# A change to a kernel

A Trainium2 kernel in Tile for eight cores. Each change is traced through the code before it is run; then its result is given, and at the end why.

## The inputs

From the reference program:

~~~python
D_MODEL = 1024
BATCH = 1
SEQ = 512
DEPTH = 2
GRID_W = 64
CTX_LEN = 256
HEAD_DIM = 64
N_HEADS = D_MODEL // HEAD_DIM
A_HEADS = 3 * N_HEADS // 8
A_KV = 2
B_HEADS = N_HEADS // 4
C_HEADS = N_HEADS - A_HEADS - B_HEADS
C_KV = 2
MIX_WIDTH = N_HEADS * HEAD_DIM
WINDOW = 128
A_BLOCK = 128
NA_KH = 8
NA_KW = 16
NA_QCOLS = 16
NA_SLAB = NA_QCOLS + NA_KW
C_BLOCK = 128
FFN_HIDDEN = ((8 * D_MODEL + 3 * 256 - 1) // (3 * 256)) * 256
ROPE_THETA = 10000.0
EPS = 1e-6
NEG_INF = -1e30
_IN_WIDTHS = (A_HEADS * HEAD_DIM, A_KV * HEAD_DIM, A_KV * HEAD_DIM,
              B_HEADS * HEAD_DIM, B_HEADS * HEAD_DIM, B_HEADS * HEAD_DIM,
              C_HEADS * HEAD_DIM, C_KV * HEAD_DIM, C_KV * HEAD_DIM)
IN_WIDTH = sum(_IN_WIDTHS)
IN_SPLIT_POINTS = tuple(int(v) for v in np.cumsum(_IN_WIDTHS)[:-1])
kernel_name = 'hymba_style_diffusion_hybrid_block'
_drawn_inputs = setup_float32
def setup_float32(seed: int = 0) -> dict:
    key = jax.random.key(0)
    ks = jax.random.split(key, 17)
    f32 = jnp.float32
    def nrm(k, shape, s):
        return jax.random.normal(k, shape, f32) * s
    return {
        'x': nrm(ks[0], (BATCH, SEQ, D_MODEL), 1.0),
        'c': nrm(ks[1], (BATCH, D_MODEL), 1.0),
        'ctx': nrm(ks[2], (BATCH, CTX_LEN, D_MODEL), 1.0),
        'c_ctx': nrm(ks[3], (D_MODEL,), 1.0),
        'w_mod': nrm(ks[4], (DEPTH, D_MODEL, 6 * D_MODEL), 0.5 * D_MODEL ** -0.5),
        'b_mod': nrm(ks[5], (DEPTH, 6 * D_MODEL), 0.01),
        'norm_attn': 1.0 + nrm(ks[6], (DEPTH, D_MODEL), 0.01),
        'norm_ffn': 1.0 + nrm(ks[7], (DEPTH, D_MODEL), 0.01),
        'w_in': nrm(ks[8], (DEPTH, D_MODEL, IN_WIDTH), D_MODEL ** -0.5),
        'qk_norm': 1.0 + nrm(ks[9], (DEPTH, 6, HEAD_DIM), 0.01),
        'sink': nrm(ks[10], (DEPTH, A_HEADS), 0.5),
        'rpb': nrm(ks[11], (DEPTH, B_HEADS, 2 * NA_KH - 1, 2 * NA_KW - 1), 0.1),
        'w_out': nrm(ks[12], (DEPTH, MIX_WIDTH, D_MODEL), MIX_WIDTH ** -0.5),
        'w_gate': nrm(ks[13], (DEPTH, D_MODEL, FFN_HIDDEN), D_MODEL ** -0.5),
        'w_up': nrm(ks[14], (DEPTH, D_MODEL, FFN_HIDDEN), D_MODEL ** -0.5),
        'w_down': nrm(ks[15], (DEPTH, FFN_HIDDEN, D_MODEL), FFN_HIDDEN ** -0.5),
    }
def setup_float32(seed=0):
    import zlib
    import numpy as np
    out = dict(_drawn_inputs(seed))
    spreads = {}
    factors = {'b_mod': 4.519, 'norm_attn': 8.0, 'norm_ffn': 8.0, 'qk_norm': 8.0, 'sink': 8.0, 'rpb': 8.0}
    for name, (base, spread) in spreads.items():
        noise = np.random.default_rng([zlib.crc32(name.encode()), seed]).standard_normal(out[name].shape)
        drawn = base * np.exp(spread * noise) if base else spread * noise
        out[name] = __import__('jax').numpy.asarray(drawn.astype(out[name].dtype))
    for name, factor in factors.items():
        out[name] = (out[name] * factor).astype(out[name].dtype)
    return out
def setup_inputs():
    return {k: jnp.asarray(v).astype(jnp.bfloat16) for k, v in setup_float32(0).items()}
~~~

## The kernel

This version passes the check below. Parts that the changes do not touch are left out, as marked.

~~~python
import numpy as np
import ml_dtypes
import concourse.bass as bass
from concourse import mybir
AF = mybir.ActivationFunctionType
OP = mybir.AluOpType
AX = mybir.AxisListType.X
bf = mybir.dt.bfloat16
f16 = mybir.dt.float16
f32 = mybir.dt.float32
f32r = mybir.dt.float32r
ALL = ("core_a", "core_b", "hbm")
# ... lines 13 to 22 left out
def _tables():
    p = np.arange(128)
    d = p % 64
    q = (p // 64) * 64 + 63 - d
    cb = np.zeros((128, 384), np.float32)
    cb[:, 0:128] = np.eye(128)
    cb[:, 128:256] = 1.0
    cb[p, 256 + q] = 1.0
    cf = np.zeros((128, 256), np.float32)
    for m in range(128):
        if m % 64 < 32:
            cf[m + 32, m] = -1.0
        else:
            cf[m - 32, m] = 1.0
    cf[:, 128:256] = (p[:, None] // 64) == (p[None, :] // 64)
    t = np.arange(512)
    inv = 10000.0 ** (-np.arange(16, dtype=np.float32) / 16)
    ang = np.concatenate([(t // 64)[:, None] * inv, (t % 64)[:, None] * inv], -1).astype(np.float32)
    cs = np.zeros((3, 128, 1024), np.float32)
    cs[0, :, :512] = np.cos(ang)[:, d % 32].T
    cs[0, :, 512:] = np.sin(ang)[:, d % 32].T
    cs[1, :, :512] = 1.0
    cs[2] = cs[0]
    c = np.arange(896)
    bb = np.zeros((3, 128, 896), np.float32)
    bb[0] = np.where(np.abs(c[None] - 384 - q[:, None]) <= 128, 0, NEG)
    ws = np.clip(q % 64 - 8, 0, 48)[:, None]
    kc = (c % 64)[None]
    bb[1] = np.where((kc >= ws) & (kc < ws + 16), 0, NEG)
    pc = np.zeros((8, 128, 16), np.float32)
    for r in range(8):
        ty = 0 if r < 3 else (1 if r < 5 else 2)
        for l in range(2):
            pc[r, l * 6 + 2 * ty, l * 2] = 0.125
            pc[r, l * 6 + 2 * ty + 1, l * 2 + 1] = 1.0
            for h in range(2):
                if ty == 0:
                    pc[r, l * 6 + 2 * r + h, 4 + l * 2 + h] = 1.0
                else:
                    pc[r, :, 8 + l * 2 + h] = NEG
        pc[r, :, 12] = 1.0 if ty == 1 else 0.0
    b16 = ml_dtypes.bfloat16
    return cb.astype(b16), np.eye(128).astype(np.float16), cf, cs, bb.astype(b16), pc
def kernel(tc, ins, outs):
    nc = tc.nc
    V, A, T, G = nc.vector, nc.scalar, nc.tensor, nc.gpsimd
    cb_n, i16_n, cf_n, cs_n, bb_n, pc_n = _tables()
    cb_d = nc.inline_tensor(cb_n, "tcb")
    i16_d = nc.inline_tensor(i16_n, "ti16")
    cf_d = nc.inline_tensor(cf_n, "tcf")
    cs_d = nc.inline_tensor(cs_n, "tcs")
    bb_d = nc.inline_tensor(bb_n, "tbb")
    pc_d = nc.inline_tensor(pc_n, "tpc")
    pid = nc.sync.partition_id()
    memo = {}
    def table(vals):
        v = vals[0]
        for i in range(1, 8):
            if vals[i] != vals[i - 1]:
                if i not in memo:
                    memo[i] = pid >= i
                v = memo[i] * (vals[i] - vals[i - 1]) + v
        return v
    Q0 = [0, 128, 256, 640, 768, 1408, 1536, 1664]
    K0 = [384, 384, 448, 896, 1024, 1792, 1792, 1856]
    K1 = [384, 448, 448, 960, 1088, 1792, 1856, 1856]
    V0 = [512, 512, 576, 1152, 1280, 1920, 1920, 1984]
    V1 = [512, 576, 576, 1216, 1344, 1920, 1984, 1984]
    TYPE = [0, 0, 0, 1, 1, 2, 2, 2]
    from contextlib import ExitStack
    with ExitStack() as st:
        st.enter_context(nc.allow_non_contiguous_dma(reason="small tables"))
        P = st.enter_context(tc.sbuf_pool(name="pers", bufs=1))
        W = st.enter_context(tc.sbuf_pool(name="work", bufs=1))
        W2 = st.enter_context(tc.sbuf_pool(name="work2", bufs=2))
        W3 = st.enter_context(tc.sbuf_pool(name="work3", bufs=3))
        W4 = st.enter_context(tc.sbuf_pool(name="work4", bufs=4))
        DR = st.enter_context(tc.tile_pool(name="dram", bufs=1, space=bass.MemoryType.DRAM))
        PS = st.enter_context(tc.psum_pool(name="ps1", bufs=8))
        sync = nc.sync.dma_start
        def bank(dt=f32, n=512):
# ... lines 104 to 140 stand in the diff
            for h in range(2):
                queue(w[:, 4 * h:4 * h + 4, 0:128], src[:, 4 * h:4 * h + 4, bass.ds(table(Q0), 128)])
            for i, tb in enumerate((K0, K1, V0, V1)):
                queue(w[:, :, 128 + 64 * i:192 + 64 * i], src[:, :, bass.ds(table(tb), 64)])
            return w
        pending = []
# ... lines 147 to 168 stand in the diff
        for s, src in ((2, ins["ctx"][0, bass.ds(pid * 32, 32)]), (0, ins["x"][0, bass.ds(pid * 32, 32)]),
                       (1, ins["x"][0, bass.ds(pid * 32 + 256, 32)])):
            queue(xrow[s][:], src)
        def load_out(l):
            w = pt([128, 8, 1024], bf, f"wout{l}", "wout")
            for h in range(8):
                queue(w[:, h, :], ins["w_out"][l, 128 * h:128 * h + 128])
            return w
        def load_ffn(l):
            g = pt([128, 8, 352], bf, f"wg{l}")
            u = pt([128, 8, 352], bf, f"wu{l}")
            for w, n in ((g, "w_gate"), (u, "w_up")):
                for h in range(2):
                    queue(w[:, 4 * h:4 * h + 4], krows(ins[n][l])[:, 4 * h:4 * h + 4])
            d = pt([128, 3, 1024], bf, f"wd{l}")
            for h in range(2):
# ... lines 185 to 190 stand in the diff
        ONES = cb[:, 128:256]
        J = cb[:, 256:384]
        epsc = pt([128, 1], f32, "epsc")
        V.memset(epsc[:], EPS)
        sg = pt([16, 128], f32, "sg")
        cc_ = pt([16, 128], f32, "cclamp")
        V.tensor_scalar(cc_[:], crow[:], -40.0, None, OP.max)
        A.activation(sg[:], cc_[:], AF.Exp, scale=-1.0)
        A.activation(sg[:], sg[:], AF.Ln, bias=1.0)
        A.activation(sg[:], sg[:], AF.Exp, scale=-1.0)
        sc = pt([16, 128], f32, "sc")
        V.tensor_tensor(sc[:], cc_[:], sg[:], OP.mult)
        sch = pt([16, 128], bf, "sch")
        V.tensor_copy(sch[:], sc[:])
        scl = pt([16, 128], bf, "scl")
        V.tensor_tensor(scl[:], sc[:], sch[:], OP.subtract)
        b = bank()
        T.matmul(b[:, 0:16], lhsT=sch[:], rhs=I[0:16, 0:16], start=True, stop=True)
        T.matmul(b[:, 16:32], lhsT=scl[:], rhs=I[0:16, 0:16], start=True, stop=True)
        sc4 = pt([128, 8, 4], bf, "sc4")
        V.tensor_copy(sc4[:].rearrange("p k (c s) -> p c s k", c=2),
                      b[:, 0:32].rearrange("p (c s k) -> p c s k", c=2, s=2))
        def gather(dst, src, ns):
            with tc.collective(replica_groups=GROUPS, shared_outs=[dst], sems=1) as cc:
                inc = cc.remote_dma_broadcast_einops(dst, src, remote_sem=cc.sems[0], repeat="R p f -> S p R f")
                cc.wait_inc(cc.sems[0], inc, acquire=[dst], expected_ns=ns)
        def a2a(dst, src, pat, ns):
            with tc.collective(replica_groups=GROUPS, shared_outs=[dst], sems=1) as cc:
                inc = cc.remote_dma_broadcast_einops(dst, src, remote_sem=cc.sems[0], rearrange=pat)
                cc.wait_inc(cc.sems[0], inc, acquire=[dst], expected_ns=ns)
        vecs = pt([128, 128], f32, "vecs")
        def modulation(w, nj, tag, l, v0, nfeed=0):
            b = bank()
            for j in range(nj):
                for k in range(8):
                    T.matmul(b[:, 4 * j:4 * j + 4], lhsT=w[:, k, j * 128:(j + 1) * 128], rhs=sc4[:, k, :],
                             start=(k == 0), stop=(k == 7))
            m4 = pt([128, nj, 4], f32, f"m4{tag}")
            V.tensor_copy(m4[:], b[:, 0:4 * nj].rearrange("p (j s) -> p j s", j=nj))
            mine = pt([128, nj, 2], f32, f"mmine{tag}")
            V.tensor_tensor(mine[:], m4[:, :, 0:2], m4[:, :, 2:4], OP.add)
# ... lines 232 to 237 stand in the diff
                            allm[:].rearrange("p r (j s) -> p s (r j)", s=2), bv, OP.add)
            for v, off in ((1, 96), (4, 112)):
                if v0 <= v < v0 + nj:
                    gv = vecs[:, off + 8 * l:off + 8 * l + 8].unsqueeze(1).broadcast_to([128, 2, 8])
# ... lines 242 to 262 stand in the diff
                if t:
                    A.activation(jk[:], xa[s][:, t, :], AF.Square, accum_out=ss[:, i:i + 1])
# ... lines 265 to 284 stand in the diff
                    if dd % 2:
# ... lines 286 to 314 stand in the diff
            G.memset(Qz[s][1][0:64, :].bitcast(f32), 0.0)
        Kh = [pt([128, 768], f32r, f"Kh{j}") for j in range(2)]
        KROW = (64, 0)
        for j in range(2):
            G.memset(Kh[j][64 - 64 * j:128 - 64 * j, :].bitcast(f32), 0.0)
            G.memset(Kh[j][KROW[j]:KROW[j] + 1, :].bitcast(f32), 1.0)
        Vt = pt([128, 6, 2, 65], f16, "Vt")
# ... lines 322 to 349 stand in the diff
            sq = W2.tile([128, 8, 32], bf, name="sq")
            A.activation(sq[:], xT[s][:], AF.Square)
            gx = W2.tile([128, 8, 32], f32, name="gx")
            V.tensor_tensor(gx[:], xT[s][:], bc(gain), OP.mult)
            yield
            b = bank()
            for k in range(8):
                T.matmul(b[:, 0:32], lhsT=ONES, rhs=sq[:, k, :], start=(k == 0), stop=(k == 7))
            rs = W2.tile([128, 32], f32, name="rs")
            A.activation(rs[:], b[:, 0:32], AF.Ln, scale=1.0 / 1024, bias=epsc[:, 0:1])
            A.activation(rs[:], rs[:], AF.Exp, scale=-0.5)
            V.tensor_tensor(gx[:], gx[:], rs[:].unsqueeze(1).broadcast_to([128, 8, 32]), OP.mult)
            h = W2.tile([128, 8, 32], f16, name="h")
            V.tensor_tensor(h[:], gx[:], bc(shift), OP.add)
            hg = W4.tile([128, 8, 8, 32], f16, name="hg", tag="hg")
            gather(hg[:].rearrange("p r k t -> p r (k t)"), h[:].rearrange("p k t -> p (k t)"), 3000)
            H[s] = hg
        def rhs_of(hg, k):
            return hg[:, k, :] if len(hg.shape) == 3 else hg[:, :, k, :]
        def proj(l, o, hg, c0):
            for k in range(8):
                T.matmul(o, lhsT=win[l][:, k, c0:c0 + 128], rhs=rhs_of(hg, k), start=(k == 0), stop=(k == 7))
        def qkv(l, s, hg, only_kv=False):
            a0 = 256 if only_kv else 0
            sl = slice(a0, 512)
            b = bank()
            if not only_kv:
                proj(l, b[:, 0:256], hg, 0)
            proj(l, b[:, 256:512], hg, 128)
            sq = W2.tile([128, 512], f32r, name="qsq")
            A.activation(sq[:, sl], b[:, sl], AF.Square)
            tg = W2.tile([128, 512], f32r, name="tg")
            for w in range(1 if only_kv else 0, 2):
                A.activation(tg[:, 256 * w:256 * w + 256], b[:, 256 * w:256 * w + 256], AF.Identity,
                             scale=gq[:, 2 * l + w:2 * l + w + 1])
            bv = bank()
            proj(l, bv[:, 0:256], hg, 256)
            vf = W2.tile([128, 256], f16, name="vf")
            A.copy(vf[:], bv[:, 0:256])
            yield
            b2 = bank()
            T.matmul(b2[:, sl], lhsT=BLK[:], rhs=sq[:, sl], start=True, stop=True)
            rs = W.tile([128, 512], f32, name="qrs")
            A.activation(rs[:, sl], b2[:, sl], AF.Ln, scale=1.0 / 64, bias=epsc[:, 0:1])
            A.activation(rs[:, sl], rs[:, sl], AF.Exp, scale=-0.5)
            y = tg[:].bitcast(f32)
            if s < 2:
                b3 = bank()
                T.matmul(b3[:, sl], lhsT=Rm[:], rhs=tg[:, sl], start=True, stop=True)
                nw = 1 if only_kv else 2
                def r3(ap):
                    return ap.rearrange("p (w t) -> p w t", w=nw)
                def tb(c):
                    return cs[:, c + 256 * s:c + 256 * s + 256].unsqueeze(1).broadcast_to([128, nw, 256])
                t1 = W2.tile([128, 512], f32, name="rt1")
                V.tensor_tensor(r3(t1[:, sl]), r3(y[:, sl]), tb(0), OP.mult)
                t2 = W.tile([128, 512], f32, name="rt2")
# ... lines 407 to 412 stand in the diff
            if not only_kv:
                for j in range(2):
                    p = slice(64 * j, 64 * j + 64)
# ... lines 416 to 425 stand in the diff
            keys = KEYS[s]
            nk = len(keys)
            sk = 2 * l + j
            nm = W2.tile([128, 2, 2], f32, name="nm")
            ng = W2.tile([128, 2], bf, name="ng")
            cbk = bank()
            for t in range(2):
                qs = Qz[s][j][:, 128 * t:128 * t + 128]
                if s < 2:
                    big = bank()
                    o = 384 - 256 * s - 128 * t
                    T.matmul(big[:], lhsT=qs, rhs=Kh[j][:, 0:512], start=True, stop=False)
                    T.matmul(big[:], lhsT=J, rhs=bias[l][:, j, o:o + 512], start=False, stop=True)
                    V.tensor_reduce(nm[:, 0, t:t + 1], big[:], AX, OP.max, negate=True)
                T.matmul(cbk[:, 256 * t:256 * t + 256], lhsT=qs, rhs=Kh[j][:, 512:768], start=True, stop=True)
            V.tensor_reduce(nm[:, 1, :], cbk[:].rearrange("p (t k) -> p t k", t=2), AX, OP.max, negate=True)
            if s < 2:
                V.scalar_tensor_tensor(ng[:], nm[:, 0, :], nsink[:, sk:sk + 1], nm[:, 1, :], OP.min, OP.min)
            else:
                V.tensor_scalar(ng[:], nm[:, 1, :], nsink[:, sk:sk + 1], None, OP.min)
            feed(nm[0:1, 1, 0:1], 2)
            yield
            rb = bank()
            kr = slice(KROW[j], KROW[j] + 1)
            for t in range(2):
                T.matmul(rb[kr, 128 * t:128 * t + 128], lhsT=ng[:, t:t + 1], rhs=I, start=True, stop=True)
            A.copy(Qz[s][j][kr, :], rb[kr, 0:256])
            ps_ = W2.tile([128, 2], f32, name=f"psk{j}")
            A.activation(ps_[:], ng[:], AF.Exp, bias=sink[:, sk:sk + 1])
            pss[s, j] = ps_
            yield
            PT = W3.tile([128, 6, 256], f16, name="PT")
            for k2 in range(nk // 2):
                b = bank()
                for kk in range(2):
                    k = keys[2 * k2 + kk]
                    o = b[:, 256 * kk:256 * kk + 256]
                    T.matmul(o, lhsT=Kh[j][:, 128 * k:128 * k + 128], rhs=Qz[s][j][:], start=True, stop=(k >= 4))
                    if k < 4:
                        for t in range(2):
                            c = 384 - 256 * s - 128 * t + 128 * k
                            T.matmul(o[:, 128 * t:128 * t + 128], lhsT=bias[l][:, j, c:c + 128], rhs=J,
                                     start=False, stop=(t == 1))
                A.activation(PT[:, 2 * k2:2 * k2 + 2, :].rearrange("p a b -> p (a b)"), b[:], AF.Exp)
            PTs[s, j] = PT
        def values(l, s):
            keys = KEYS[s]
            nk = len(keys)
            O = W2.tile([128, 2, 2, 64], f16, name="O")
            b = bank()
            for j in range(2):
                for t in range(2):
                    o = b[:, 65 * (2 * j + t):65 * (2 * j + t) + 65]
                    for ki, k in enumerate(keys):
                        T.matmul(o, lhsT=PTs[s, j][:, ki, 128 * t:128 * t + 128], rhs=Vt[:, k, j, :],
                                 start=(ki == 0), stop=(ki == nk - 1))
            ov = b[:, 0:260].rearrange("p (j t d) -> p j t d", j=2, d=65)
            rc = W2.tile([128, 2, 2], f32, name="rc")
            for j in range(2):
                V.tensor_tensor(rc[:, j, :], ov[:, j, :, 64], pss[s, j][:], OP.add)
            V.reciprocal(rc[:], rc[:])
            for j in range(2):
                V.tensor_tensor(O[:, :, j, :], ov[:, j, :, 0:64], rc[:, j, :].unsqueeze(2).broadcast_to([128, 2, 64]), OP.mult)
            yield
            b = bank(f16, 1024)
            for t in range(2):
                T.transpose(b[:, 128 * t:128 * t + 128], O[:, t].rearrange("p j d -> p (j d)"), i16[:])
            oT = W2.tile([128, 256], f16, name="oT")
            V.tensor_copy(oT[:], b[:, 0:256])
            oA = W2.tile([128, 8, 32], f16, name="oA")
            a2a(oA[:], oT[:], "R p (S f) -> S p R f", 2000)
            oAs[s] = oA
        def out_proj(l, s):
            oA = oAs[s]
            b = bank()
            for k in range(8):
                for r in range(8):
                    T.matmul(b[:, 32 * k:32 * k + 32], lhsT=wout[l][:, r, k * 128:(k + 1) * 128], rhs=oA[:, r, :],
                             start=(r == 0), stop=(r == 7))
            add_residual(l, s, b, 2)
            yield from norm_gather(l, s, 3)
        def add_residual(l, s, b, v):
            t = W2.tile([128, 8, 32], f32, name="go")
            V.tensor_tensor(t[:], b[:, 0:256].rearrange("p (k t) -> p k t", k=8), bc(mvec(l, s, v)), OP.mult)
            V.tensor_tensor(xT[s][:], xT[s][:], t[:], OP.add)
        turn = [0]
        RC = [None] * 3
        def ffn(l, s):
            hg = H[s]
            wg, wu, wd = wffn[l]
            act = W2.tile([128, 3, 256], bf, name="act")
            for m in range(3):
                h = HT[m]
                b = bank()
                for i, w in ((0, wg), (256, wu)):
                    for k in range(8):
                        T.matmul(b[0:h, i:i + 256], lhsT=w[:, k, 128 * m:128 * m + h], rhs=rhs_of(hg, k),
                                 start=(k == 0), stop=(k == 7))
                e = W2.tile([128, 256], f32, name="se")
                gc = W2.tile([128, 256], f32, name="gc")
                V.tensor_scalar(gc[0:h], b[0:h, 0:256], -40.0, None, OP.max)
                A.activation(e[0:h], gc[0:h], AF.Exp, scale=-1.0)
                A.activation(e[0:h], e[0:h], AF.Ln, bias=1.0)
                A.activation(e[0:h], e[0:h], AF.Exp, scale=-1.0)
                gs = W.tile([128, 256], f32, name="gs")
                V.tensor_tensor(gs[0:h], gc[0:h], e[0:h], OP.mult)
                V.tensor_tensor(act[0:h, m, :], b[0:h, 256:512], gs[0:h], OP.mult)
                feed(gs[0:1, 0:1], 2)
                yield
            turn[0] += 1
            part = pt([128, 8, 8, 32], bf, f"part{turn[0]}", f"x{turn[0] % 2}")
            for k2 in range(4):
                b = bank()
                for kk in range(2):
                    k = 2 * k2 + kk
                    for m in range(3):
                        h = HT[m]
                        T.matmul(b[:, 256 * kk:256 * kk + 256], lhsT=wd[0:h, m, k * 128:(k + 1) * 128],
                                 rhs=act[0:h, m, :], start=(m == 0), stop=(m == 2))
                src = b[:].rearrange("p (k r t) -> p r k t", k=2, r=8)
                if k2 % 2:
                    A.copy(part[:, :, 2 * k2:2 * k2 + 2, :], src)
                else:
                    V.tensor_copy(part[:, :, 2 * k2:2 * k2 + 2, :], src)
                if k2 < 3:
                    yield
            rec = pt([128, 8, 256], bf, f"rec{turn[0]}", f"x{2 + turn[0] % 2}")
            a2a(rec[:], part[:].rearrange("p r k t -> p r (k t)"), "R p S f -> S p R f", 3000)
            RC[s] = rec
        def ffn_sum(l, s):
            rec = RC[s]
            b = bank()
            for r in range(8):
                T.matmul(b[:, 0:256], lhsT=I, rhs=rec[:, r, :], start=(r == 0), stop=(r == 7))
            add_residual(l, s, b, 5)
            if l == 0:
                yield from norm_gather(1, s, 0)
                return
            xo = W2.tile([128, 8, 32], bf, name="xo")
            V.tensor_copy(xo[:], xT[s][:])
            yield
            b = bank(bf, 1024)
            for k in range(8):
                T.transpose(b[0:32, 128 * k:128 * k + 128], xo[:, k, :], I)
            yo = W.tile([32, 1024], bf, name="yo")
            V.tensor_copy(yo[:], b[0:32, :])
            ya = pt([32, 8, 1024], bf, f"ya{s}", "wout")
            gather(ya[:], yo[:], 3500)
            sync(out=outs[0][0, 256 * s:256 * s + 256].rearrange("(r p) f -> p r f", p=32), in_=ya[:])
        live = {}
        def go(name, make=None, n=1):
            if name not in live:
                live[name] = make()
            for _ in range(n):
                if next(live[name], "end") == "end":
                    del live[name]
                    return
        def Hd(l, s, j, n=1):
            go(("h", s, j), lambda: head(l, s, j), n)
        def Va(l, s):
            go(("v", s), lambda: values(l, s))
        def Qk(l, s):
            go(("q", s), lambda: qkv(l, s, h0[s] if l == 0 else H[s], l == 1 and s == 2))
        def Op(l, s):
            go(("o", s), lambda: out_proj(l, s))
        def Ff(l, s, n=1):
# ... lines 592 to 624 stand in the diff
            Hd(l, 0, 1)
            mid(1)
            Hd(l, 1, 1)
            Hd(l, 0, 1)
            Hd(l, 1, 0)
            Va(l, 0)
            Hd(l, 1, 0)
            Va(l, 0)
            Hd(l, 1, 1)
            mid(2)
            Hd(l, 1, 1)
            mid(3)
            Va(l, 1)
            mid(4)
# ... lines 639 to 644 stand in the diff
                Op(0, 2)
# ... lines 646 to 657 stand in the diff
        Ff(0, 1)
        Su(0, 2)
        Ff(0, 1)
        Su(0, 0)
        Ff(0, 1, 2)
        Su(0, 0)
        Ff(0, 1, 2)
        feed(xT[0][0:1, 0, 0:1], 99)
# ... lines 666 to 674 stand in the diff
        Op(1, 0)
        Op(1, 1)
        Op(1, 1)
        Ff(1, 0, 7)
        Ff(1, 1, 3)
        Su(1, 0)
        Ff(1, 1, 2)
        Su(1, 0)
        Ff(1, 1, 2)
        Su(1, 1)
        Su(1, 1)
        assert not live, live
~~~

## The check

Each version is built for the chip and then run in the instruction-level simulator with its race detector on. The run must end, and the outputs must be finite and agree with the reference within bounds. A version can fail by a data race, a semaphore race, a deadlock, NaN or inf, wrong values, a read of memory that it has not written, or a refusal by the build. The simulator fills memory that was never written with NaN and refuses most reads of bytes that still belong to an earlier tile. Tile gives a tile its slot at its first write; tiles of one tag take their slots in the order in which the code first writes them, while other ready work may be reordered; a deadlock over slots is found when the kernel is built. The race detector takes semaphore waits and drains, with what follows from them, as order. Queue order serves between TensorE's matmuls and transposes, except in the row-tile case below; on another engine it does not order a compute instruction's write after an earlier compute instruction's read, whatever the distance. It also counts as data races, when nothing orders them, two engines on one PSUM bank and 32-partition quadrant, reads included; two matmuls from different row tiles of one tiling mode into one bank and quadrant; and two Pool instructions in which different Q7 cores both read or both write the same 16 partitions, the cores being counted from each operand's start partition. A wait on an engine's compute instruction covers its earlier compute instructions. Most reads of SBUF or PSUM bytes last written under another tensor's name are refused, padding included.

## Change 1, to the kernel above

~~~diff
--- before.py
+++ after.py
@@ -104,37 +104,39 @@
             return PS.tile([128, n], dt, name="bank", tag="bank")
         def pt(shape, dt, name, tag=None):
             return P.tile(shape, dt, name=name, tag=tag or name)
+        st.enter_context(tc.manual_schedule(engines={
+            mybir.EngineType.PE, mybir.EngineType.DVE, mybir.EngineType.Activation, mybir.EngineType.SP}))
         A.preload_act_table_set("natural_log_exp_and_others")
         def krows(ap):
             return ap.rearrange("(k p) c -> p k c", p=128)
         crow = pt([16, 128], bf, "crow")
         sync(out=crow[0:8, :], in_=ins["c"][0, :].rearrange("(k p) -> k p", p=128))
         nc.scalar.dma_start(out=crow[8:16, :], in_=ins["c_ctx"][:].rearrange("(k p) -> k p", p=128))
-        cb = pt([128, 384], bf, "cb")
-        sync(out=cb[:], in_=cb_d[:, :])
-        i16 = pt([128, 128], f16, "i16")
-        pc = pt([128, 16], f32, "pc")
-        rrow = pt([60, 31], bf, "rrow")
-        wm0 = pt([128, 8, 256], bf, "wm0", "wm0")
-        sync(out=wm0[:], in_=krows(ins["w_mod"][0])[:, :, bass.ds(pid * 256, 256)])
-        xa = [None] * 3
-        sync(out=i16[:], in_=i16_d[:, :])
-        for s, src in ((2, ins["ctx"][0]), (0, ins["x"][0, 0:256]), (1, ins["x"][0, 256:512])):
-            xa[s] = pt([128, 2, 1024], bf, f"xa{s}", f"x{s}")
-            sync(out=xa[s][:], in_=src.rearrange("(t p) d -> p t d", p=128))
-        sync(out=pc[:], in_=pc_d[bass.ds(pid, 1)].rearrange("o p f -> (o p) f"))
-        for l in range(2):
-            sync(out=rrow[30 * l:30 * l + 30, :],
-                 in_=ins["rpb"][l, bass.ds(table([0, 0, 0, 0, 2, 2, 2, 2]), 2)].rearrange("h r j -> (h r) j"))
         brow = pt([96, 128], bf, "brow")
         nc.scalar.dma_start(out=brow[:], in_=ins["b_mod"][:, :].rearrange("l (j p) -> (l j) p", p=128))
         grow = pt([32, 128], bf, "grow")
         nc.scalar.dma_start(out=grow[0:16, :], in_=ins["norm_attn"][:, :].rearrange("l (j p) -> (l j) p", p=128))
         nc.scalar.dma_start(out=grow[16:32, :], in_=ins["norm_ffn"][:, :].rearrange("l (j p) -> (l j) p", p=128))
+        cb = pt([128, 384], bf, "cb")
+        sync(out=cb[:], in_=cb_d[:, :])
+        wm0 = pt([128, 8, 256], bf, "wm0", "wm0")
+        sync(out=wm0[:], in_=krows(ins["w_mod"][0])[:, :, bass.ds(pid * 256, 256)])
+        xa = [None] * 3
+        for s, src in ((2, ins["ctx"][0]), (0, ins["x"][0, 0:256]), (1, ins["x"][0, 256:512])):
+            xa[s] = pt([128, 2, 1024], bf, f"xa{s}", f"x{s}")
+            sync(out=xa[s][:], in_=src.rearrange("(t p) d -> p t d", p=128))
+        i16 = pt([128, 128], f16, "i16")
+        sync(out=i16[:], in_=i16_d[:, :])
+        pc = pt([128, 16], f32, "pc")
+        sync(out=pc[:], in_=pc_d[bass.ds(pid, 1)].rearrange("o p f -> (o p) f"))
         qkrow = pt([12, 64], bf, "qkrow")
-        nc.scalar.dma_start(out=qkrow[:], in_=ins["qk_norm"][:, :, :].rearrange("l j d -> (l j) d"))
+        sync(out=qkrow[:], in_=ins["qk_norm"][:, :, :].rearrange("l j d -> (l j) d"))
         sinkc = pt([12, 1], bf, "sinkc")
-        nc.scalar.dma_start(out=sinkc[:], in_=ins["sink"][:, :].rearrange("l h -> (l h)").unsqueeze(1))
+        sync(out=sinkc[:], in_=ins["sink"][:, :].rearrange("l h -> (l h)").unsqueeze(1))
+        rrow = pt([60, 31], bf, "rrow")
+        for l in range(2):
+            sync(out=rrow[30 * l:30 * l + 30, :],
+                 in_=ins["rpb"][l, bass.ds(table([0, 0, 0, 0, 2, 2, 2, 2]), 2)].rearrange("h r j -> (h r) j"))
         def load_win(l):
             w = pt([128, 8, 384], bf, f"win{l}")
             src = krows(ins["w_in"][l])
@@ -147,22 +149,33 @@
         def queue(dst, src):
             pending.append((dst, src))
         def feed(gate, n=1):
-            for _ in range(n):
-                if pending:
-                    dst, src = pending.pop(0)
+            for i in range(min(n, len(pending))):
+                dst, src = pending.pop(0)
+                if i == 0:
                     e = dst
                     while len(e.shape) > 2:
                         e = e[:, 0]
                     V.tensor_copy(e[0:1, 0:1], gate)
-                    sync(out=dst, in_=src)
+                sync(out=dst, in_=src)
         win = [load_win(0)]
         cf = pt([128, 256], f32, "cf")
         queue(cf[:], cf_d[:, :])
+        zd = DR.tile([60, 128], bf, name="zd")
+        braw = []
+        def load_bias(l):
+            w = pt([128, 29, 64], bf, f"braw{l}", ("braw", "wm0")[l])
+            for up in range(2):
+                base = zd[:]
+                src = bass.AP(base.tensor, base.offset + (30 * l + 1 - up) * 128,
+                              [[1, 64], [128, 29], [1, 64]])
+                queue(w[64 * up:64 * up + 64], src)
+            braw.append(w)
         cs = pt([128, 1024], f32, "cs")
         queue(cs[:], cs_d[bass.ds(table(TYPE), 1)].rearrange("o p f -> (o p) f"))
         wm1 = pt([128, 8, 512], bf, "wm1", "wm")
         for h in range(2):
             queue(wm1[:, 4 * h:4 * h + 4], krows(ins["w_mod"][0])[:, 4 * h:4 * h + 4, bass.ds(pid * 512 + 2048, 512)])
+        load_bias(0)
         bb = pt([128, 896], bf, "bb")
         queue(bb[:], bb_d[bass.ds(table(TYPE), 1)].rearrange("o p f -> (o p) f"))
         xrow = [pt([32, 1024], bf, f"xrow{s}", ("x3", "xr1", "xr2")[s]) for s in range(3)]
@@ -185,6 +198,7 @@
                 queue(d[:, h, :], ins["w_down"][l, 128 * h:128 * h + 128])
             queue(d[0:96, 2, :], ins["w_down"][l, 256:352])
             return g, u, d
+        load_bias(1)
         wout = [load_out(0)]
         wffn = [load_ffn(0)]
         I = cb[:, 0:128]
@@ -232,6 +246,7 @@
             feed(mine[0:1, 0, 0:1], nfeed)
             allm = pt([128, 8, 2 * nj], f32, f"mall{tag}")
             gather(allm[:], mine[:].rearrange("p j s -> p (j s)"), 1000)
+            yield
             mv = pt([128, 2, nj, 8], f32, f"mv{tag}")
             bv = vecs[:, 48 * l + 8 * v0:48 * l + 8 * v0 + 8 * nj].unsqueeze(1).broadcast_to([128, 2, 8 * nj])
             V.tensor_tensor(mv[:].rearrange("p s v d -> p s (v d)"),
@@ -242,21 +257,23 @@
                     V.scalar_tensor_tensor(mv[:, :, v - v0, :], mv[:, :, v - v0, :], 1.0, gv, OP.add, OP.mult)
             for v in range(nj):
                 M[l, v0 + v] = mv[:, :, v, :]
+            yield
         M = {}
         def mvec(l, s, v):
             return M[l, v][:, s // 2, :]
         def bc(ap, n=32):
             return ap.unsqueeze(2).broadcast_to([128, 8, n])
+        mod_a = modulation(wm0, 2, "a", 0, 0, 6)
+        next(mod_a)
         b = bank()
         T.matmul(b[:, 0:96], lhsT=brow[:], rhs=I[0:96, 0:96], start=True, stop=True)
         T.matmul(b[:, 96:128], lhsT=grow[:], rhs=I[0:32, 0:32], start=True, stop=True)
         V.tensor_copy(vecs[:], b[:, 0:128])
-        modulation(wm0, 2, "a", 0, 0, 6)
         ss = pt([128, 6], f32, "ss")
         rf = pt([128, 6], f32, "rf")
         xh = [pt([128, 2, 1024], f16, f"xh{s}", ("wg1", "wu1", "wd1")[s]) for s in range(3)]
         h0 = [None] * 3
-        def stats(s):
+        def square(s):
             for t in range(2):
                 jk = W.tile([128, 1024], bf, name=f"junk{t}")
                 i = 2 * s + t
@@ -265,20 +282,28 @@
                 else:
                     V.tensor_tensor_reduce(jk[:], xa[s][:, t, :], xa[s][:, t, :], 1.0, 0.0, OP.mult, OP.add,
                                            accum_out=ss[:, i:i + 1])
+        def rstd(s):
             c2 = slice(2 * s, 2 * s + 2)
             A.activation(rf[:, c2], ss[:, c2], AF.Ln, scale=1.0 / 1024, bias=epsc[:, 0:1])
             A.activation(rf[:, c2], rf[:, c2], AF.Exp, scale=-0.5)
+        def scale(s):
             for t in range(2):
                 i = 2 * s + t
-                V.tensor_scalar(xh[s][:, t, :], xa[s][:, t, :], rf[:, i:i + 1], None, OP.mult)
-        def first_h(s):
-            h0[s] = W4.tile([128, 8, 256], f16, name=f"h0{s}", tag="hg")
+                (G if t else V).tensor_scalar(xh[s][:, t, :], xa[s][:, t, :], rf[:, i:i + 1], None, OP.mult)
+        hb = {}
+        def flip(s):
+            hb[s] = []
             for d4 in range(2):
                 b = bank(f16, 1024)
                 for dd in range(4):
                     for t in range(2):
                         o = 256 * dd + 128 * t
                         T.transpose(b[:, o:o + 128], xh[s][:, t, 512 * d4 + 128 * dd:512 * d4 + 128 * dd + 128], i16[:])
+                hb[s].append(b)
+        def first_h(s):
+            h0[s] = W4.tile([128, 8, 256], f16, name=f"h0{s}", tag="hg")
+            for d4 in range(2):
+                b = hb[s][d4]
                 for dd in range(4):
                     k = 4 * d4 + dd
                     gn, sh = mvec(0, s, 1)[:, k:k + 1], mvec(0, s, 0)[:, k:k + 1]
@@ -286,29 +311,28 @@
                         A.activation(h0[s][:, k, :], b[:, 256 * dd:256 * dd + 256], AF.Identity, scale=gn, bias=sh)
                     else:
                         V.tensor_scalar(h0[s][:, k, :], b[:, 256 * dd:256 * dd + 256], gn, sh, OP.mult, OP.add)
-            feed(h0[s][0:1, 7, 0:1], 5)
-        for s in (2, 0, 1):
-            stats(s)
-        first_h(2)
-        Rm = pt([128, 128], f32r, "Rm")
-        V.tensor_copy(Rm[:], cf[:, 0:128])
-        BLK = pt([128, 128], f32r, "BLK")
-        V.tensor_copy(BLK[:], cf[:, 128:256])
+        square(2)
+        rstd(2)
+        square(0)
+        scale(2)
+        flip(2)
+        rstd(0)
         selb = pt([12, 8], bf, "selb")
-        V.tensor_copy(selb[:], pc[0:12, 0:8])
-        b = bank()
+        G.tensor_copy(selb[:], pc[0:12, 0:8])
         qk2 = pt([12, 2, 64], bf, "qk2")
-        V.tensor_copy(qk2[:], qkrow[:].unsqueeze(1).broadcast_to([12, 2, 64]))
+        G.tensor_copy(qk2[:], qkrow[:].unsqueeze(1).broadcast_to([12, 2, 64]))
         sk2 = pt([12, 128], bf, "sk2")
-        V.tensor_copy(sk2[:], sinkc[:].broadcast_to([12, 128]))
-        T.matmul(b[:, 0:4], lhsT=qk2[:].rearrange("p a b -> p (a b)"), rhs=selb[:, 0:4], start=True, stop=True)
-        T.matmul(b[:, 4:8], lhsT=sk2[:], rhs=selb[:, 4:8], start=True, stop=True)
+        G.tensor_copy(sk2[:], sinkc[:].broadcast_to([12, 128]))
         gq = pt([128, 4], f32, "gq")
-        V.tensor_copy(gq[:], b[:, 0:4])
         sink = pt([128, 4], f32, "sinkt")
-        V.tensor_tensor(sink[:], b[:, 4:8], pc[:, 8:12], OP.add)
         nsink = pt([128, 4], f32, "nsink")
-        V.tensor_scalar(nsink[:], sink[:], -1.0, None, OP.mult)
+        def small_vectors():
+            b = bank()
+            T.matmul(b[:, 0:4], lhsT=qk2[:].rearrange("p a b -> p (a b)"), rhs=selb[:, 0:4], start=True, stop=True)
+            T.matmul(b[:, 4:8], lhsT=sk2[:], rhs=selb[:, 4:8], start=True, stop=True)
+            V.tensor_copy(gq[:], b[:, 0:4])
+            V.tensor_tensor(sink[:], b[:, 4:8], pc[:, 8:12], OP.add)
+            V.tensor_scalar(nsink[:], sink[:], -1.0, None, OP.mult)
         Qz = [[pt([128, 256], f32r, f"Qz{s}{j}") for j in range(2)] for s in range(3)]
         for s in range(3):
             G.memset(Qz[s][0][64:128, :].bitcast(f32), 0.0)
@@ -322,28 +346,25 @@
         G.memset(Vt[:, :, :, 64:65], 1.0)
         zt = pt([60, 128], bf, "zt")
         G.memset(zt[:], 0.0)
-        V.tensor_scalar(zt[:, 48:79], rrow[:], pc[0:60, 12:13], None, OP.mult)
-        zd = DR.tile([60, 128], bf, name="zd")
+        G.tensor_scalar(zt[:, 48:79], rrow[:], pc[0:60, 12:13], None, OP.mult)
         sync(out=zd[:], in_=zt[:])
         bias = []
-        for l in range(2):
-            braw = pt([128, 29, 64], bf, f"braw{l}", "braw")
-            for up in range(2):
-                base = zd[:]
-                src = bass.AP(base.tensor, base.offset + (30 * l + 1 - up) * 128,
-                              [[1, 64], [128, 29], [1, 64]])
-                sync(out=braw[64 * up:64 * up + 64], in_=src)
+        def make_bias(l):
             bt = pt([128, 2, 896], bf, f"bias{l}")
             for h in range(2):
-                V.tensor_tensor(bt[:, h, :], braw[:, 15 * h:15 * h + 14, :].rearrange("p r c -> p (r c)"), bb[:], OP.add)
+                G.tensor_tensor(bt[:, h, :], braw[l][:, 15 * h:15 * h + 14, :].rearrange("p r c -> p (r c)"), bb[:], OP.add)
             bias.append(bt)
+        Rm = pt([128, 128], f32r, "Rm")
+        G.tensor_copy(Rm[:], cf[:, 0:128])
+        BLK = pt([128, 128], f32r, "BLK")
+        G.tensor_copy(BLK[:], cf[:, 128:256])
         xT = [pt([128, 8, 32], f32, f"xT{s}") for s in range(3)]
         def load_residual():
             for s in (2, 0, 1):
                 b = bank(bf, 1024)
                 for k in range(8):
                     T.transpose(b[:, 32 * k:32 * k + 32], xrow[s][:, 128 * k:128 * k + 128], I[0:32, 0:32])
-                V.tensor_copy(xT[s][:].rearrange("p a b -> p (a b)"), b[:, 0:256])
+                A.copy(xT[s][:].rearrange("p a b -> p (a b)"), b[:, 0:256])
         H = [None] * 3
         def norm_gather(l, s, vg):
             gain, shift = mvec(l, s, vg + 1), mvec(l, s, vg)
@@ -407,6 +428,11 @@
                 V.tensor_tensor(r3(t2[:, sl]), r3(b3[:, sl]), tb(512), OP.mult)
                 V.tensor_tensor(t1[:, sl], t1[:, sl], t2[:, sl], OP.add)
                 y = t1[:]
+            bt = bank(f16, 1024)
+            for t in range(2):
+                T.transpose(bt[:, 128 * t:128 * t + 128], vf[:, 128 * t:128 * t + 128], i16[:])
+            V.tensor_copy(Vt[:, 2 * s:2 * s + 2, :, 0:64], bt[:, 0:256].rearrange("p (t h d) -> p t h d", t=2, h=2))
+            yield
             for j in range(2):
                 p = slice(64 * j, 64 * j + 64)
                 V.tensor_tensor(Kh[j][p, 256 * s:256 * s + 256], y[p, 256:512], rs[p, 256:512], OP.mult)
@@ -416,10 +442,6 @@
                     V.tensor_tensor(Qz[s][j][p, :], y[p, 0:256], rs[p, 0:256], OP.mult)
                     if l:
                         G.memset(Qz[s][j][KROW[j]:KROW[j] + 1, :].bitcast(f32), 0.0)
-            bt = bank(f16, 1024)
-            for t in range(2):
-                T.transpose(bt[:, 128 * t:128 * t + 128], vf[:, 128 * t:128 * t + 128], i16[:])
-            V.tensor_copy(Vt[:, 2 * s:2 * s + 2, :, 0:64], bt[:, 0:256].rearrange("p (t h d) -> p t h d", t=2, h=2))
         KEYS = ((0, 1, 2, 3, 4, 5), (0, 1, 2, 3, 4, 5), (4, 5))
         PTs, pss, oAs = {}, {}, [None] * 3
         def head(l, s, j):
@@ -592,33 +614,47 @@
             go(("f", s), lambda: ffn(l, s), n)
         def Su(l, s):
             go(("s", s), lambda: ffn_sum(l, s))
-        st.enter_context(tc.manual_schedule(engines={mybir.EngineType.PE}))
+        next(mod_a)
+        first_h(2)
+        scale(0)
+        square(1)
+        flip(0)
+        rstd(1)
+        first_h(0)
+        small_vectors()
+        feed(h0[0][0:1, 7, 0:1], 4)
+        scale(1)
         Qk(0, 2)
-        first_h(0)
+        flip(1)
+        Qk(0, 2)
+        first_h(1)
+        feed(h0[1][0:1, 7, 0:1], 6)
         Qk(0, 0)
         Qk(0, 2)
-        first_h(1)
-        Hd(0, 2, 0)
-        Qk(0, 1)
-        Hd(0, 2, 1)
         Qk(0, 0)
         Hd(0, 2, 0)
         Hd(0, 2, 1)
+        Qk(0, 1)
+        Qk(0, 0)
         Hd(0, 2, 0)
         Hd(0, 2, 1)
-        modulation(wm1, 4, "b", 0, 2)
         Qk(0, 1)
+        Hd(0, 2, 0)
+        Hd(0, 2, 1)
+        mod_b = modulation(wm1, 4, "b", 0, 2)
+        next(mod_b)
+        make_bias(0)
+        Qk(0, 1)
+        load_residual()
         Va(0, 2)
-        load_residual()
         wm2 = pt([128, 8, 768], bf, "wm2", "wm")
         for h in range(4):
             queue(wm2[:, 2 * h:2 * h + 2], krows(ins["w_mod"][1])[:, 2 * h:2 * h + 2, bass.ds(pid * 768, 768)])
         win.append(load_win(1))
-        Va(0, 2)
         def attend(l, mid=lambda i: None):
             Hd(l, 0, 0)
+            mid(0)
             Hd(l, 0, 1)
-            mid(0)
             Hd(l, 0, 0)
             Hd(l, 1, 0)
             Hd(l, 0, 0)
@@ -639,6 +675,11 @@
             Va(l, 1)
             Op(l, 0)
         def mid0(i):
+            if i == 0:
+                Va(0, 2)
+            if i == 1:
+                next(mod_b)
+                make_bias(1)
             if i == 2:
                 Op(0, 2)
             if i == 4:
@@ -646,12 +687,14 @@
         attend(0, mid0)
         wffn.append(load_ffn(1))
         wout.append(load_out(1))
-        modulation(wm2, 6, "c", 1, 0)
+        mod_c = modulation(wm2, 6, "c", 1, 0)
+        next(mod_c)
         Op(0, 0)
         Op(0, 1)
         Ff(0, 2)
         Op(0, 1)
         Ff(0, 2, 6)
+        next(mod_c)
         Ff(0, 0, 7)
         Ff(0, 1)
         Su(0, 2)
@@ -666,9 +709,12 @@
         Qk(1, 2)
         Qk(1, 0)
         Qk(1, 2)
+        Qk(1, 2)
         Su(0, 1)
         Qk(1, 0)
         Su(0, 1)
+        Qk(1, 0)
+        Qk(1, 1)
         Qk(1, 1)
         Qk(1, 1)
         attend(1)
~~~

### Trace

**Step 1. The hunks, in order.**
- Hunk 1: `manual_schedule` now covers PE, DVE, Activation and SP from the start. Loads are regrouped; `qkrow` and `sinkc` move to SP.
- Hunk 2: `feed` gates only its first transfer. `zd` is created early, `load_bias` queues its reads, and `load_bias(0)` enters `pending` after `wm1`.
- Hunk 3: `load_bias(1)` is queued before `wout`; its tile takes tag `wm0`.
- Hunk 4: `modulation` gains two yields.
- Hunk 5: `mod_a` is started before `vecs` is written; `stats` is split into `square`, `rstd`, `scale`.
- Hunk 6: half of `scale` goes to Pool; `flip` holds two banks per stream in `hb`.
- Hunk 7: `first_h` loses its `feed(..., 5)`; small vectors are deferred; `selb`, `qk2`, `sk2` move to Pool.
- Hunk 8: `zt`, the bias sums, `Rm` and `BLK` move to Pool; `load_residual` copies on ACT.
- Hunk 9: `qkv` gains a second yield; the `Vt` write precedes it.
- Hunks 10 to 13: the main sequence, `attend`, `mid0`, `mod_c` and layer 1 `Qk` calls are rearranged.

**Step 2. Legality of the new Pool operands.** `(G if t else V).tensor_scalar(xh[s]...)` reads `xa` and `rf`, both SBUF. `make_bias` reads `braw[l]` and `bb`, both SBUF. The `selb`, `qk2`, `sk2`, `zt`, `Rm` and `BLK` operands are SBUF too. The PSUM page of the Trainium skill bars Pool from PSUM, and none of these touches it. All start at partition 0, so the Q7 core numbering agrees between `G.memset(zt[:], 0.0)` and `G.tensor_scalar(zt[:, 48:79], ...)`. Closed.

**Step 3. Does the queued bias load precede the write of `zd`?** Number `pending` from 0. `load_win(0)` queues two in `for h in range(2)` and four in `enumerate((K0, K1, V0, V1))`: entries 0 to 5. Then `cf` is 6, `cs` 7, `wm1` 8 and 9, `load_bias(0)` 10 and 11, `bb` 12, `xrow` 13 to 15, `load_bias(1)` 16 and 17, `wout` 18 to 25, and `wffn` 26 to 32 (g 26, 27; u 28, 29; d 30 to 32). `wm2` later adds 33 to 36.

`sync(out=zd[:], in_=zt[:])` stands in the setup. Entries 10 and 11 leave only at `feed(h0[1]..., 6)`, after it. The highest address for `l=1, up=0` is row 59, column 126, inside `[60, 128]`. This order holds.

**Step 4. The generator order of `modulation`.** The first `next(mod_a)` reads `wm0` and `sc4`, then feeds 6 and gathers. `vecs` is written next, and the second `next` reads it. `M[0, 0..1]` therefore exists before `first_h(2)`. `mod_b` finishes at `mid(1)`, before `Op(0, 2)` at `mid(2)` reads `M[0, 2]`. `mod_c` finishes before `Su(0, 2)`. Closed.

**Step 5. Slots across the new yield in `qkv`.** `qrs` has one slot and now lives from stage 2 to stage 3. Layer 0 runs stream 2 stages 1 and 2, stream 0 stage 1, stream 2 stage 3, stream 0 stage 2, stream 1 stage 1, stream 0 stage 3, then stream 1 stages 2 and 3. No second `qrs` is written while one is live. Layer 1 runs 2:1, 0:1, 2:2, 2:3, 0:2, 0:3, 1:1, 1:2, 1:3, with the same result. `tg` never has more than two live tiles. Every stream gets three calls, so `live` empties. No slot cycle here.

**Step 6. Banks held by `flip`.** `flip(2)` holds two until `first_h(2)`, `flip(0)` two until `first_h(0)`, and `flip(1)` two across one stage of `Qk(0, 2)`. That stage first writes `b2` and then `bt`; `b3` is skipped for `s == 2`. Four of eight banks are in use at most. Closed.

**Step 7. Who has written each queued tile before its first read?** The old `first_h` fed 5 per call, and `feed` is the only thing that issues a queued DMA. The setup after `mod_a` in the new code is `square`, `rstd`, `scale`, `flip`, the Pool copies, the memsets, `zd`, then:

`G.tensor_copy(Rm[:], cf[:, 0:128])`
`G.tensor_copy(BLK[:], cf[:, 128:256])`

Is `cf` issued by then? The only earlier feed is `feed(mine[0:1, 0, 0:1], nfeed)` with `nfeed` 6. Its loop runs `i` = 0 to 5 and pops entries 0 to 5, the six `win` pieces; the last is V1. `cf` is entry 6 and stays in `pending`. The next feed is `feed(h0[0][0:1, 7, 0:1], 4)`, which follows `next(mod_a)`, `first_h(2)` and the other calls, well after the `Rm` lines. Even the one-element gate write of `cf` comes from that later feed.

In the old code `first_h(2)` had fed 5 more, making 11 popped, and the `Rm` copy came after that call. The new order removed that cover. The two Pool copies thus read `cf`, tag `cf`, before any instruction writes it. A dependency follows the order of the code, so the later DMA becomes a write after this read, not its source. The read is of a tile with no contents and no slot yet.

**Step 8. Do the remaining feeds keep pace?** The new pops are 6, 4 and 6, then 2 for each of six layer 0 heads: 28. The old pops were 6 + 15 + 12 = 33, which equals the old queue through `wm2` (14 + 8 + 7 + 4 = 33). The new queue through `wm2` is 37 entries.

At `mid(2)` all six first stages have run, so `wout` (to entry 25) is issued before `Op(0, 2)`. At `mod_c = modulation(wm2, ...)`, however, entries 28 to 36 remain in `pending`. `T.matmul(... lhsT=w[:, k, ...])` then reads `wm2` with none of its four pieces issued. `Ff(0, 2)` likewise reads `wu` (28, 29) before its own `feed(gs[0:1, 0:1], 2)`. These are further reads of unwritten tiles, later in the code.

**Step 9. `braw1` in tag `wm0`.** It takes 29·64·2 = 3712 bytes against 4096. `wm0` is last read in the first part of `mod_a`, and `braw1` is first written by the first head's feed. Entries 16 and 17 leave there, before `make_bias(1)`. Closed.

**Step 10. Weighing.** The schedule and slots hold. The `cf` read is certain on every schedule and met first; the `wm2` and `wu` reads are of the same kind and come later. The refusal may come at the build, since the tile has no slot at that read, but the fault is a read of never written memory. The forecast is that the version fails on reading `cf` before any write.

Verdict before the run: it reads memory that it has not written, or goes out of bounds (chance of passing: 4 in 100).

### Result

The version read memory that it had not written, or went out of bounds.

~~~text
concourse.bass_interp.WorkerFailure: Worker process crashed during simulation: 1 (exit code 1), 2 (exit code 1), 3 (exit code 1), 4 (exit code 1), 5 (exit code 1), 6 (exit code 1), 7 (exit code 1), 8 (exit code 1)
Worker 1 raised RuntimeError: Attempt to read data for sbuf tensor cf_149 (id: 20) accessed memory that's uninitialized
(The other workers' errors are in this exception's `raised`, and on stderr.)
~~~

## Trying a fix

Step 7 found it: the message's `cf_149` is `cf`, entry 6, while `nfeed` 6 stops at entry 5. Its feed grows to 7 and the next shrinks to 3. Step 8's shortfall, 28 pops against 37, is met by 9 at `mod_b`.

~~~diff
--- before.py
+++ after.py
@@ -264,5 +264,5 @@
         def bc(ap, n=32):
             return ap.unsqueeze(2).broadcast_to([128, 8, n])
-        mod_a = modulation(wm0, 2, "a", 0, 0, 6)
+        mod_a = modulation(wm0, 2, "a", 0, 0, 7)
         next(mod_a)
         b = bank()
@@ -623,5 +623,5 @@
         first_h(0)
         small_vectors()
-        feed(h0[0][0:1, 7, 0:1], 4)
+        feed(h0[0][0:1, 7, 0:1], 3)
         scale(1)
         Qk(0, 2)
@@ -642,5 +642,5 @@
         Hd(0, 2, 0)
         Hd(0, 2, 1)
-        mod_b = modulation(wm1, 4, "b", 0, 2)
+        mod_b = modulation(wm1, 4, "b", 0, 2, 9)
         next(mod_b)
         make_bias(0)
~~~

The pops become 7, 3, 6, 4, 9 and 8, in all 37, so `cf` precedes `Rm`, and `wu` and `wm2` precede their matmuls. The bias reads still follow the write of `zd`. `wout1` starts at entry 50, popped only in `Ff(0, 1)`, after the last reads of `wout0`. No tile is added. The remaining risk is a race from the fixed DVE and SP order, which the first fault may have hidden. Chance of passing: 77 in 100.

The patched version passed the check.

The run confirms the two moved feed counts and the 9 at `mod_b` together; neither was tested alone, so the need for the 9 rests on step 8's count, and the patched version was not run on a chip. The patch cures the fault: `cf` is loaded before both Pool copies. Every part of the change stays. It gives up some spacing, since nine transfers now leave behind one gate.

## Why change 1 failed

The rule is the check's: a tile read earlier in program order than any write has no contents, and a later load can only follow that read. Before the change `first_h(2)` ended with a feed of 5, so eleven entries were out before the copies. By the code a chip would be harmed as well: `BLK` and `Rm` would take leftover SBUF bytes into the query and key norm and the rotation (not run).

The trace in hindsight. The forecast was right, and step 7 decided it. Step 1 is false in "Hunks 10 to 13": the diff has 14 hunks; the tenth removes the old `Vt` block, and the layer 1 `Qk` calls stand in the fourteenth. Step 1 also misplaces two items: hunk 4 gives `modulation` one yield and hunk 5 the other, and `rstd` and `scale` are split off in hunk 6, not hunk 5. The result settles step 10's "may come at the build": the build finished and the simulation stopped. Step 8's second fault was not reached in the failing run. The patched version does not have it: its pops before `mod_c` equal the 37 entries through `wm2`, and it passed.

To carry over. When a change moves, removes or resizes calls that release queued loads, number the queue and count the pops before each first read of a queued tile, including readers moved to another engine.
